# A change to a kernel

A Trainium2 kernel in Tile. Each change is traced through the code before it is run; then its result is given, and at the end why.

## The reference

~~~python
import math
import jax, jax.numpy as jnp
from jax import lax
import numpy as np
D_MODEL = 1024
BATCH = 1
SEQ = 1024
DEPTH = 2
N_MIXERS = 2
N_HEADS = 16
HEAD_DIM = D_MODEL // N_HEADS
CONV_WIDTH = 3
BRANCHES = ((128, 1), (512, 4), (2048, 16))
NUM_BUCKETS = 32
MAX_DISTANCE = 2048
D_FF = ((8 * D_MODEL // 3 + 255) // 256) * 256
EPS = 1e-6
NEG_INF = -1e30
kernel_name = "hybrid_shortconv_dilated_attn_swiglu"
def rms_norm(x, g):
    xf = x.astype(jnp.float32)
    y = xf * lax.rsqrt(jnp.mean(xf * xf, axis=-1, keepdims=True) + EPS)
    return (y * g.astype(jnp.float32)).astype(x.dtype)
def t5_bucket(dist):
    exact = NUM_BUCKETS // 2
    df = jnp.maximum(dist, 1).astype(jnp.float32)
    large = exact + (jnp.log(df / exact) / math.log(MAX_DISTANCE / exact)
                     * (NUM_BUCKETS - exact)).astype(jnp.int32)
    large = jnp.minimum(large, NUM_BUCKETS - 1)
    return jnp.where(dist < exact, dist, large)
def short_conv_mixer(h, w_in, conv_k, w_out):
    b, c, u = jnp.split(h @ w_in, 3, axis=-1)
    y = lax.conv_general_dilated(
        c * u, conv_k[:, None, :].astype(u.dtype),
        window_strides=(1,), padding=[(CONV_WIDTH - 1, 0)],
        dimension_numbers=("NWC", "WIO", "NWC"),
        feature_group_count=D_MODEL)
    return (b * y) @ w_out
def dilated_branch(q, k, v, rel_bias, window, dilation):
    bsz, seq, nh, dh = q.shape
    blk = window // dilation
    L = seq // dilation
    nb = -(-L // blk)
    Lp = nb * blk
    def sub(t):
        t = t.reshape(bsz, L, dilation, nh, dh).transpose(0, 2, 1, 3, 4)
        t = jnp.pad(t, ((0, 0), (0, 0), (0, Lp - L), (0, 0), (0, 0)))
        return t.reshape(bsz, dilation, nb, blk, nh, dh)
    def with_prev(t):
        prev = jnp.pad(t, ((0, 0), (0, 0), (1, 0), (0, 0), (0, 0), (0, 0)))[:, :, :-1]
        return jnp.concatenate([prev, t], axis=3)
    qb = sub(q)
    kk = with_prev(sub(k))
    vv = with_prev(sub(v))
    s = jnp.einsum("brnqhd,brnkhd->brnhqk", qb, kk,
                   preferred_element_type=jnp.float32) * (HEAD_DIM ** -0.5)
    qi = jnp.arange(blk)[:, None]
    ki = jnp.arange(2 * blk)[None, :]
    rel = qi + blk - ki
    band = (rel >= 0) & (rel <= blk)
    valid_start = (jnp.arange(nb)[:, None, None] > 0) | (ki >= blk)[None]
    mask = band[None] & valid_start
    bias = rel_bias[t5_bucket(jnp.clip(rel, 0) * dilation)]
    s = s + bias.transpose(2, 0, 1).astype(jnp.float32)
    s = jnp.where(mask[:, None], s, NEG_INF)
    lse = jax.nn.logsumexp(s, axis=-1)
    p = jnp.exp(s - lse[..., None])
    o = jnp.einsum("brnhqk,brnkhd->brnqhd", p.astype(v.dtype), vv,
                   preferred_element_type=jnp.float32)
    o = o.reshape(bsz, dilation, Lp, nh, dh)[:, :, :L]
    o = o.transpose(0, 2, 1, 3, 4).reshape(bsz, seq, nh, dh)
    lse = lse.transpose(0, 1, 2, 4, 3).reshape(bsz, dilation, Lp, nh)[:, :, :L]
    lse = lse.transpose(0, 2, 1, 3).reshape(bsz, seq, nh)
    return o, lse
def dilated_attention_mixer(h, w_qkv, w_out, rel_bias):
    bsz, seq, _ = h.shape
    qkv = (h @ w_qkv).reshape(bsz, seq, 3, N_HEADS, HEAD_DIM)
    q, k, v = qkv[:, :, 0], qkv[:, :, 1], qkv[:, :, 2]
    outs, lses = [], []
    for window, dilation in BRANCHES:
        o, l = dilated_branch(q, k, v, rel_bias, window, dilation)
        outs.append(o)
        lses.append(l)
    alpha = jax.nn.softmax(jnp.stack(lses, axis=0), axis=0)
    o = jnp.sum(alpha[..., None] * jnp.stack(outs, axis=0), axis=0)
    return o.reshape(bsz, seq, D_MODEL).astype(h.dtype) @ w_out
def swiglu(h, w_gate, w_up, w_down):
    return (jax.nn.silu(h @ w_gate) * (h @ w_up)) @ w_down
def setup_inputs(seed: int = 0) -> dict:
    key = jax.random.key(seed)
    ks = jax.random.split(key, 14)
    n_conv = (DEPTH + 1) // 2
    n_attn = DEPTH // 2
    f32 = jnp.float32
    nrm = lambda k, shape, scale: jax.random.normal(k, shape, f32) * scale
    return {
        "x": nrm(ks[0], (BATCH, SEQ, D_MODEL), 1.0),
        "mix_norm": 1.0 + nrm(ks[1], (DEPTH, D_MODEL), 0.05),
        "ffn_norm": 1.0 + nrm(ks[2], (DEPTH, D_MODEL), 0.05),
        "final_norm": 1.0 + nrm(ks[3], (D_MODEL,), 0.05),
        "conv_w_in": nrm(ks[4], (n_conv, D_MODEL, 3 * D_MODEL), D_MODEL ** -0.5),
        "conv_kernel": nrm(ks[5], (n_conv, CONV_WIDTH, D_MODEL), CONV_WIDTH ** -0.5),
        "conv_w_out": nrm(ks[6], (n_conv, D_MODEL, D_MODEL), D_MODEL ** -0.5),
        "attn_w_qkv": nrm(ks[7], (n_attn, D_MODEL, 3 * D_MODEL), D_MODEL ** -0.5),
        "attn_w_out": nrm(ks[8], (n_attn, D_MODEL, D_MODEL), D_MODEL ** -0.5),
        "rel_bias": nrm(ks[9], (NUM_BUCKETS, N_HEADS), 0.2),
        "ffn_w_gate": nrm(ks[10], (DEPTH, D_MODEL, D_FF), D_MODEL ** -0.5),
        "ffn_w_up": nrm(ks[11], (DEPTH, D_MODEL, D_FF), D_MODEL ** -0.5),
        "ffn_w_down": nrm(ks[12], (DEPTH, D_FF, D_MODEL), D_FF ** -0.5),
    }
def reference(x, mix_norm, ffn_norm, final_norm, conv_w_in, conv_kernel, conv_w_out,
              attn_w_qkv, attn_w_out, rel_bias, ffn_w_gate, ffn_w_up, ffn_w_down):
    for i in range(DEPTH):
        h = rms_norm(x, mix_norm[i])
        j = i // N_MIXERS
        if i % N_MIXERS == 0:
            x = x + short_conv_mixer(h, conv_w_in[j], conv_kernel[j], conv_w_out[j])
        else:
            x = x + dilated_attention_mixer(h, attn_w_qkv[j], attn_w_out[j], rel_bias)
        h = rms_norm(x, ffn_norm[i])
        x = x + swiglu(h, ffn_w_gate[i], ffn_w_up[i], ffn_w_down[i])
    return rms_norm(x, final_norm)
_drawn_inputs = setup_inputs
def setup_inputs(seed=0):
    import zlib
    import numpy as np
    out = dict(_drawn_inputs(seed))
    spreads = {}
    factors = {'rel_bias': 3.245}
    for name, (base, spread) in spreads.items():
        noise = np.random.default_rng([zlib.crc32(name.encode()), seed]).standard_normal(out[name].shape)
        drawn = base * np.exp(spread * noise) if base else spread * noise
        out[name] = __import__('jax').numpy.asarray(drawn.astype(out[name].dtype))
    for name, factor in factors.items():
        out[name] = (out[name] * factor).astype(out[name].dtype)
    return out
~~~

## The kernel

This version passes the check below. Parts that the changes do not touch are left out, as marked.

~~~python
import math
from contextlib import ExitStack
import numpy as np
import concourse.bass as bass
import concourse.tile as tile
from concourse import bass_isa, mybir
from concourse._compat import with_exitstack
F32 = mybir.dt.float32
F32R = mybir.dt.float32r
AF = mybir.ActivationFunctionType
ALU = mybir.AluOpType
PSUM = bass.MemoryType.PSUM
DRAM = bass.MemoryType.DRAM
S = 1024
D = 1024
DF = 2816
H = 16
KT = D // 128
FT = DF // 128
HALF = 512
NPAIR = H // 2
# ... lines 22 to 24 left out
MAXDIST = 2048
WINOGRAD = (1, 2, 6, 5, 7, 3, 4)
def paired(pairs, chunk, tiles):
    order = [f for c in range(0, pairs, chunk) for a in range(2) for f in range(2 * c + a, 2 * (c + chunk), 2)]
# ... lines 29 to 34 stand in the diff
A1, E1 = 23, 31
A2, E2 = 95, 7
N1, N2 = A1 * E1, A2 * E2
L1 = 15 * A1 + 16
# ... lines 39 to 63 left out
def view(t, off, dims):
    return bass.AP(tensor=t.tensor, offset=t.offset + off, ap=[t.ap[0]] + [list(d) for d in dims])
@with_exitstack
def trunk(ctx: ExitStack, tc: tile.TileContext, x, gains_in, cwi, ck, cwo, wqkv, wo, relb,
          wg, wu, wd, oneh, ident, out):
    nc = tc.nc
    consts = ctx.enter_context(tc.tile_pool(name="consts", bufs=1))
    pages = ctx.enter_context(tc.tile_pool(name="pages", bufs=1))
    psum = ctx.enter_context(tc.tile_pool(name="psum", bufs=8, space=PSUM))
    dram = ctx.enter_context(tc.tile_pool(name="dram", bufs=1, space=DRAM))
    ctx.enter_context(tc.manual_schedule())
    def page(name, dt=F32):
        return pages.tile([128, 1024], dt, name=name, tag="page", bufs=PAGES)
    scope = {}
    def half_page(name, dt=F32):
        return scope["pool"].tile([128, 512], dt, name=name, tag="half", bufs=scope["halves"])
    def bank():
        return psum.tile([128, 512], F32, name="bank", tag="bank")
    def half(h):
        return slice(h * HALF, (h + 1) * HALF)
    gains = consts.tile([128, 5, KT], F32)
    taps = consts.tile([128, KT, 3], F32)
    ones = consts.tile([128, 128], F32)
    eye = consts.tile([128, 128], F32)
# ... lines 88 to 94 stand in the diff
                t = page("w", F32R)
                dst = t[:, :w], t[:, HALF:HALF + w]
            else:
# ... lines 98 to 104 stand in the diff
    combos = {}
    def load_raw(upto):
        while raw_state[0] < min(upto + 1, len(raw_src)):
            i = raw_state[0]
            raw_tile[i] = page("raw")
            nc.sync.dma_start(raw_tile[i][:, :raw_src[i].shape[1]], raw_src[i])
            raw_state[0] += 1
    def get_raw(i, ahead=2):
        load_raw(i + ahead)
        return raw_tile[i]
    def ensure(upto):
        while op_state[0] < min(upto + 1, len(ops)):
            made[op_state[0]] = ops[op_state[0]][1]()
            op_state[0] += 1
    def take(key, ahead=1):
        i = op_state[1]
        assert ops[i][0] == key, (ops[i][0], key)
        ensure(i + ahead)
        op_state[1] += 1
        return made.pop(i)
    def add_slab(key, src):
# ... lines 126 to 132 stand in the diff
            eng.tensor_tensor(out=c, in0=a, in1=b, op=op)
            return c
# ... lines 135 to 171 stand in the diff
        for u in range(nu):
            rows = ((0, 1), (2, 5), (3, 6), (4, 7))[u] if u < 4 else (2 * u, 2 * u + 1)
# ... lines 174 to 183 stand in the diff
            for n in range(0, KT, 4):
# ... lines 185 to 203 stand in the diff
    add_ffn(1)
    def product(w, ks, acts, banks):
        whi, wlo = w
        n = len(ks)
        for i, k in enumerate(ks):
            ahi, alo = acts[k]
            a = slice(i * 128, (i + 1) * 128)
            first, last = i == 0, i == n - 1
# ... lines 212 to 218 left out
    def run(*gens):
        for _ in zip(*gens):
            pass
        for g in gens:
            for _ in g:
                pass
# ... lines 225 to 231 left out
    X = [None] * KT
    class Norm:
        def __init__(self, gi):
            self.g = gi
            self.h = {}
            self.acc = self.rstd = None
# ... lines 238 to 250 left out
        def add(self, k):
            hi, lo = page("h_hi", F32R), page("h_lo", F32R)
            nc.scalar.activation(hi, X[k], AF.Identity, scale=self.gain(k))
            nc.vector.scalar_tensor_tensor(lo, X[k], self.gain(k), hi, op0=ALU.mult, op1=ALU.subtract)
            self.h[k] = (hi, lo)
            self.square(k)
        def stats(self, c0, c1):
            w = c1 - c0
            nt = w // 128
            b = bank()
# ... lines 261 to 267 stand in the diff
            for p0 in range(0, nt, 4):
                n = min(4, nt - p0)
                diag = half_page("diag")
                nc.vector.tensor_tensor(out=view(diag, 0, [[128, n], [1, 128]]),
                                        in0=view(eye, 0, [[0, n], [1, 128]]),
                                        in1=view(r, p0, [[1, n], [0, 128]]), op=ALU.mult)
# ... lines 274 to 283 left out
    def bias_tables():
# ... lines 285 to 304 left out
        nc.vector.tensor_tensor(out=d, in0=d, in1=m, op=ALU.subtract)
        nc.scalar.activation(d, d, AF.Exp)
        nc.scalar.activation(d, d, AF.Ln, bias=1.0)
        nc.vector.tensor_tensor(out=b2, in0=m, in1=d, op=ALU.add)
        nc.gpsimd.dma_start(tables[:, 0:G0], t[0][:H, :G0])
# ... lines 310 to 316 stand in the diff
                          for q in range(pairs) for m in range(1, 8)}
# ... lines 318 to 323 stand in the diff
            return self.b[m][k]
        def hi(self, m, k, t, eng=nc.vector):
# ... lines 326 to 333 stand in the diff
                nc.tensor.matmul(b, hi[:, a], bhi, start=start and k == 0, stop=False, skip_group_check=True)
                nc.tensor.matmul(b, hi[:, a], blo, start=False, stop=False, skip_group_check=True)
                nc.tensor.matmul(b, lo[:, a], bhi, start=False, stop=k == n - 1, skip_group_check=True)
        def save(self, b):
            t = half_page("part")
            nc.scalar.activation(t, b, AF.Copy)
            return t
        def add(self, t, b):
            nc.vector.tensor_tensor(out=t, in0=t, in1=b, op=ALU.add)
            return t
        def bank(self):
            b = bank()
            self.banks.add(b.tensor.name)
            return b
        def fresh(self, v, name):
            return half_page(name) if v.tensor.name in self.banks else v
        def first(self, u):
            d = self.st[u]
            if "q" in d:
                self.add(d["u1"], d.pop("q"))
            return d["u1"]
# ... lines 355 to 387 left out
        def store(self, q, c, g):
            if q >= self.pairs:
                nc.gpsimd.dma_start(self.plain[2 * q + c[0]][:, half(c[1])], g)
                return
            self.quads[q, c] = g
            if c != (0, 1):
# ... lines 394 to 403 stand in the diff
            for n in ns:
                X[n] = page("x")
                nc.sync.dma_start(X[n], self.source[n])
        def feed(self, c):
            tiles = None
            for m in WINOGRAD + (None,):
                new = None
                if m:
                    new = [half_page("hin") for k in range(self.chunk)]
# ... lines 413 to 419 stand in the diff
                tiles, last = new, m
                if m:
                    self.b[m] = [None] * self.chunk
                    yield
# ... lines 424 to 429 left out
        def down(self, c, n, feed):
            p, r = {}, {}
            later = {2: (1,), 6: (3,), 5: (4,), 7: (6,), 3: (5,), 4: (7,)}
            def add(n, h, b):
                nc.vector.tensor_tensor(out=X[n][:, half(h)], in0=X[n][:, half(h)], in1=b, op=ALU.add)
            for m in WINOGRAD:
                for k in (n, n + 2):
                    if m == 1:
                        p[k] = bank()
                    if m == 5:
# ... lines 440 to 449 stand in the diff
            self.base = op_state[1]
            last = self.nu - 1
            def filled(n):
                start(n)
                if self.order[n][0] == last and n >= self.at(last, 2) - self.base:
                    ensure(self.base + n + 2)
                    next(feed, None)
# ... lines 457 to 462 stand in the diff
                self.down(c, 0, feed)
                feed = self.feed(c + self.chunk) if c + self.chunk < self.pairs else self.feed_last()
                self.down(c, 4, feed)
# ... lines 466 to 473 stand in the diff
            nc.vector.scalar_tensor_tensor(lo, t, self.norm.gain(n), hi, op0=ALU.mult, op1=ALU.subtract)
        def squares(self, ns, h):
            for n in ns:
                self.norm.square(n, h * HALF, h * HALF + HALF, eng=nc.gpsimd)
        def operands(self):
            gain, stt = self.norm.gain, nc.vector.scalar_tensor_tensor
            a, b = half(0), half(1)
            for k in range(4):
                self.operand(1, k, k, X[k][:, a])
            yield
            for k in range(4):
                self.operand(2, k, 4 + k, X[4 + k][:, a])
            yield
# ... lines 487 to 501 stand in the diff
            for lo in los:
# ... lines 503 to 522 stand in the diff
            nc.gpsimd.tensor_copy(cols(p, 1, 31), cols(self.g[t, h], 448, 31))
            nc.gpsimd.tensor_copy(cols(p, 0, 1), cols(self.g[t, 0], 479, 1) if h else zcol)
# ... lines 525 to 602 stand in the diff
            super().__init__(i, norm, FT, FFN_PAIRS, FFN_CHUNK, FT, spill)
            self.f, self.xg, self.xd, self.gate = {}, {}, {}, {}
        def scaled(self, n, h, t, x=None):
            rstd = self.norm.rstd[:, half(h)]
            if x is None:
                nc.vector.scalar_tensor_tensor(t, X[n][:, half(h)], self.norm.gain(n), rstd, op0=ALU.mult, op1=ALU.mult)
# ... lines 609 to 611 left out
        def first_half(self):
            lo = None
            for k in range(KT):
# ... lines 615 to 619 left out
                lo = nxt
                yield
            lo()
        def gained(self, n):
# ... lines 624 to 626 left out
            if n >= 4:
                self.xd[n - 4] = X[n - 4][:, half(1)]
                eng = nc.vector if n == KT - 1 else nc.gpsimd
                eng.tensor_tensor(out=self.xd[n - 4], in0=t, in1=self.xg[n - 4], op=ALU.subtract)
        def second_half(self):
            tt = lambda eng, out, a, b, op: eng.tensor_tensor(out=out, in0=a, in1=b, op=op)
            lo = lambda: None
            rstd = self.norm.rstd[:, half(1)]
# ... lines 635 to 637 left out
            for k in range(4):
# ... lines 639 to 643 left out
                lo = nxt
# ... lines 645 to 660 left out
            lo = lambda: None
            for k in range(4):
# ... lines 663 to 666 left out
                lo = nxt
# ... lines 668 to 676 left out
            X[:] = [None] * KT
        def out(self, u, c, v):
            if u % 2 == 0:
                g = self.gate[u, c] = self.fresh(v, "gate")
                nc.scalar.activation(g, v, AF.Silu)
# ... lines 682 to 688 stand in the diff
                if n == 0:
                    next(stats)
                    last_step()
                    ensure(self.at(2, 2))
                elif n == 1:
                    run(stats)
# ... lines 695 to 709 left out
            key = ("d", self.key)
# ... lines 711 to 716 left out
    def by_columns(key, ks, acts, pieces, each, between, wide=4, ahead=1):
# ... lines 718 to 734 left out
    def into_ffn(i, norm):
        sw = Swiglu(i, norm)
        pre = []
        def step(k):
            next(pre[0], None)
            sw.gained(k)
# ... lines 741 to 765 left out
    def load_bias(h):
        t = scope["pool"].tile([128, L1 + L2], F32, name="bias", tag="bias", bufs=2)
        base = tables.offset + h * G3
        for r4 in range(4):
            nc.sync.dma_start(t[32 * r4:32 * r4 + 32, 0:L1],
                              bass.AP(tensor=tables.tensor, offset=base + A1 * r4, ap=[[4 * A1, 4], [1, 8], [1, L1]]))
        nc.sync.dma_start(t[:, L1:L1 + L2], bass.AP(tensor=tables.tensor, offset=base + G0,
# ... lines 773 to 782 stand in the diff
        def class_dst(t, h):
            return view(t, h * HALF, [[128, 4], [32, 4], [1, 32]])
        def to_blocks(dst, src):
            for h in range(2):
                nc.scalar.activation(view(dst, h * HALF, [[128, 4], [8, 16], [1, 8]]),
                                     view(src, h * HALF, [[8, 4], [32, 16], [1, 8]]), AF.Copy)
        parts = {}
        def qkv(p, first=False):
            parts[p] = {}
# ... lines 792 to 812 stand in the diff
                    yield from product(w, range(KT), norm.h, {HALVES[h]: b})
                    held.append((part, h, b))
# ... lines 815 to 825 stand in the diff
            QS[p] = page("qa", F32R), page("qb", F32R)
            QLO[p] = page("ql", F32R)
            KB[p] = page("kba", F32R), page("kbb", F32R)
            (ka, kb), (qa, qb) = KS[p], QS[p]
            sub = lambda out, a, b: nc.vector.tensor_tensor(out=out, in0=a, in1=b, op=ALU.subtract)
            copy = lambda out, a: nc.scalar.activation(out, a, AF.Copy)
            for h in range(2):
# ... lines 833 to 841 left out
                copy(qb[0:64, s], q[64:128])
                yield
                sub(QLO[p][0:64, s], q[0:64], qa[0:64, s])
                sub(QLO[p][64:128, s], q[64:128], qb[64:128, s])
# ... lines 846 to 863 stand in the diff
            kb, q2 = KB[p][a], QLO[p][part]
            bias = st["bias"]
            lf, lh, ld, lp = page("lf"), half_page("lh"), page("ld"), page("lp")
            st.update(lf=lf, lh=lh, ld=ld, lp=lp)
            def mm(o, k, u, qoff, qdims):
                k = k[:, u * 128:u * 128 + 128]
                nc.tensor.matmul(o, k, view(qs, qoff, qdims), start=True, stop=False)
                nc.tensor.matmul(o, k[part], view(q2, qoff, qdims), start=False, stop=True)
# ... lines 872 to 893 left out
            for j in range(0, 8, 2):
# ... lines 895 to 906 left out
                step = blk(j + 2) - blk(j + 1) if n == 2 else 8
# ... lines 908 to 934 left out
            def mm(ih, off, dims, u, rhs, first=False, last=False):
                nc.tensor.matmul(view(acc[ih], off, dims), vx[:, u, 64 * a:64 * a + 128], rhs,
                                 start=first, stop=last)
# ... lines 938 to 975 left out
        def slot(n, dense, ndense, late=0):
# ... lines 977 to 998 left out
            for i in range(8):
# ... lines 1000 to 1002 left out
                if i >= late:
                    other(1)
                    used += 1
            run(sc)
            run(pv)
            if a == 1 and p + 1 < NPAIR:
# ... lines 1009 to 1018 stand in the diff
                    if a == 1:
                        run(extra)
                    if n < H:
                        live[n] = new
                        run(softmax(new))
                other(left * (i + 1) // 8 - left * i // 8)
            run(extra)
        def load_attended(ps):
            raw = {p: page("oin") for p in ps}
# ... lines 1028 to 1049 left out
        for i, _ in enumerate(qkv(0, first=True)):
# ... lines 1051 to 1055 left out
        for p in range(NPAIR):
            last = p == NPAIR - 1
# ... lines 1058 to 1071 left out
            raw_tile[i] = page("raw")
        raw_state[0] = 5
        half_of = lambda t, src, h: nc.sync.dma_start(t[:, half(h)], src[:, half(h)])
        raw = lambda i, h: half_of(raw_tile[i], raw_src[i], h)
# ... lines 1076 to 1096 left out
    with tc.tile_pool(name="first", bufs=1) as scope["pool"]:
        scope["halves"] = 20
        conv = Conv(Norm(0))
        sw, group1, *rest = into_ffn(0, Norm(2))
        conv.mix(group1)
        norm = Norm(1)
# ... lines 1103 to 1108 left out
    with tc.tile_pool(name="second", bufs=1) as scope["pool"]:
        scope["halves"] = 8
        acts = attention(norm)
    with tc.tile_pool(name="third", bufs=1) as scope["pool"]:
# ... lines 1113 to 1115 left out
        norm = Norm(4)
        def final(key, ks, hid):
            pieces = ((0, HALF), (HALF, 768), (768, S))
            def finish(i, ns, rstd, on_pool):
                s = slice(*pieces[i])
                for n in ns:
                    eng = nc.gpsimd if on_pool(n) else nc.vector
# ... lines 1123 to 1146 left out
def layouts(i):
    def tiles(w):
        k, n = w.shape
        return w.reshape(k // 128, 128, n // 128, 128).transpose(2, 1, 0, 3).reshape(n // 128, 128, k)
    def rows(w, pairs, chunk):
        k = w.shape[0] // 128
# ... lines 1153 to 1158 stand in the diff
        x=x, gains=cols(gains),
# ... lines 1160 to 1166 stand in the diff
        ffn_w_down=np.stack([rows(w, FFN_PAIRS, FFN_CHUNK) for w in i["ffn_w_down"]]),
        one_hot=bucket_rows(), identity=np.eye(128, dtype=np.float32),
    )
def kernel(**inputs):
    import concourse.bacc as bacc
    from concourse.bass_utils import run_bass_kernel_spmd
# ... lines 1173 to 1185 left out
~~~

## The check

Each version is built for the chip and then run in the instruction-level simulator with its race detector on. The run must end, and the outputs must be finite and agree with the reference within bounds. A version can fail by a data race, a semaphore race, a deadlock, NaN or inf, wrong values, a read of memory that it has not written, or a refusal by the build. The simulator fills memory that was never written with NaN and refuses most reads of bytes that still belong to an earlier tile. Tile gives a tile its slot at its first write; tiles of one tag take their slots in the order in which the code first writes them, while other ready work may be reordered; a deadlock over slots is found when the kernel is built.

## Change 1, to the kernel above

~~~diff
--- before.py
+++ after.py
@@ -29,6 +29,7 @@
     return order + list(range(2 * pairs, tiles))
 FFN_PAIRS, FFN_CHUNK = 9, 3
 CONV_PAIRS, CONV_CHUNK = 2, 2
+CONV = "conv"
 PAGES = 41
 SOFT = 4
 FIN0 = 2
@@ -88,7 +89,7 @@
     eps = consts.tile([128, 1], F32)
     scratch = consts.tile([128, 1], F32)
     zcol = consts.tile([128, 2, 1], F32)
-    def split(src, dst=None):
+    def split(src, dst=None, eng=nc.vector):
         w = src.shape[1]
         if dst is None:
             if w <= HALF:
@@ -98,7 +99,7 @@
                 dst = page("w_hi", F32R)[:, :w], page("w_lo", F32R)[:, :w]
         hi, lo = dst
         nc.scalar.activation(hi, src, AF.Copy)
-        nc.vector.tensor_tensor(out=lo, in0=src, in1=hi, op=ALU.subtract)
+        eng.tensor_tensor(out=lo, in0=src, in1=hi, op=ALU.subtract)
         return hi, lo
     raw_src, raw_tile, raw_state = [], {}, [0]
     ops, made, op_state = [], {}, [0, 0]
@@ -126,7 +127,7 @@
         i = len(raw_src)
         raw_src.append(src)
         ops.append((key, lambda: split(get_raw(i)[:, :src.shape[1]])))
-    def add_pair(u, rows, w, eng, upto):
+    def add_pair(u, rows, w, eng, upto, low=()):
         t = {}
         def combo(a, b, op):
             c = half_page("combo")[:, :w]
@@ -135,37 +136,40 @@
         def raw(m, n, h):
             load_raw(upto(m))
             return raw_tile[rows[n]][:, h * w:h * w + w]
-        def sums():
-            t[5] = combo(raw(6, 1, 0), raw(6, 1, 1), ALU.add)
-            t[6] = combo(t[5], raw(6, 0, 0), ALU.subtract)
         def summed(m):
             if m not in t:
                 if m == 7:
                     t[7] = combo(raw(7, 0, 0), raw(7, 1, 0), ALU.subtract)
                 elif m == 3:
-                    t[3] = combo(raw(3, 0, 1), t.pop(6), ALU.subtract)
+                    t[3] = combo(raw(3, 0, 1), t[6], ALU.subtract)
                 else:
                     t[5] = combo(raw(6, 1, 0), raw(6, 1, 1), ALU.add)
                     t[6] = combo(t[5], raw(6, 0, 0), ALU.subtract)
             return t[m]
         def part(m):
-            return split(summed(m) if m == 6 else (summed(m), t.pop(m))[0])
+            if m in (1, 2, 4):
+                src = raw(m, *{1: (0, 0), 2: (0, 1), 4: (1, 1)}[m])
+            else:
+                src = summed(m) if m == 6 else (summed(m), t.pop(m))[0]
+            return split(src, None, nc.gpsimd if m in low else nc.vector)
         combos[u] = summed
-        make = {
-            1: lambda: split(raw(1, 0, 0)), 2: lambda: split(raw(2, 0, 1)),
-            6: lambda: part(6), 5: lambda: part(5), 7: lambda: part(7), 4: lambda: split(raw(4, 1, 1)),
-            3: lambda: part(3),
-        }
-        return {m: (("m", u, m), f) for m, f in make.items()}
-    def unit_order(nu):
-        order = [(0, 1), (1, 1), (0, 2), (1, 2), (2, 1), (2, 2), (3, 1), (0, 6), (3, 2), (0, 7), (0, 5), (0, 4), (0, 3),
-                 (1, 6), (1, 5), (1, 7), (2, 6), (1, 4), (1, 3), (2, 5), (2, 7), (3, 6), (2, 4), (2, 3),
-                 (3, 5), (3, 7), (4, 1), (4, 2), (3, 4), (3, 3)]
+        return {m: (("m", u, m), lambda m=m: part(m)) for m in WINOGRAD}
+    def unit_order(nu, conv):
+        order = [(0, 1), (1, 1), (0, 2), (1, 2), (2, 1), (2, 2), (3, 1)]
+        if conv:
+            order += [(0, 6), (1, 6), (3, 2)] + [(u, m) for m in (7, 5, 4, 3) for u in (0, 1)]
+            order += [(2, 6), (2, 5), (2, 7)]
+        else:
+            order += [(0, 6), (3, 2), (0, 7), (0, 5), (0, 4), (0, 3), (1, 6), (1, 5), (1, 7), (2, 6), (1, 4), (1, 3),
+                      (2, 5), (2, 7)]
+        order += [(3, 6), (2, 4), (2, 3), (3, 5), (3, 7), (4, 1), (4, 2), (3, 4), (3, 3)]
         for u in range(4, nu - 1):
             order += [(u, 6), (u, 5), (u, 7), (u + 1, 1), (u + 1, 2)]
-            if u < nu - 2:
+            if conv or u < nu - 2:
                 order += [(u, 4), (u, 3)]
         u = nu - 1
+        if conv:
+            return order + [(u, m) for m in (6, 5, 7, 4, 3)]
         return order + [(u, 6), (u - 1, 4), (u, 5), (u, 7), (u - 1, 3), (u, 4), (u, 3)]
     def add_units(key, nu, column):
         units, slabs, base = [], {}, len(raw_src)
@@ -174,10 +178,12 @@
             for n in range(2):
                 slabs[rows[n]] = column(u, n)
             ahead = {0: (2, 5), 1: (3, 7), 2: (4, 7), 3: (4, 9)}.get(u, (2 * u + 3, 2 * u + 3))
-            units.append(add_pair((key, u), [base + r for r in rows], HALF, nc.vector,
-                                  lambda m, a=ahead: base + a[m > 2]))
+            units.append(add_pair((key, u), [base + r for r in rows], HALF,
+                                  nc.gpsimd if key == CONV and u < 2 else nc.vector,
+                                  lambda m, a=ahead: base + a[m > 2],
+                                  {0: (5, 4), 1: (2, 5, 4), 2: (1, 2)}.get(u, ()) if key == CONV else ()))
         raw_src.extend(slabs[r] for r in range(2 * nu))
-        ops.extend(units[u][m] for u, m in unit_order(nu))
+        ops.extend(units[u][m] for u, m in unit_order(nu, key == CONV))
     def add_down(key, w, pairs, chunk, last):
         for c in range(0, pairs, chunk):
             cols = slice(c * 256, (c + chunk) * 256)
@@ -185,19 +191,23 @@
                 r = len(raw_src)
                 raw_src.extend(w[n + b][:, cols] for b in range(4))
                 two = [add_pair((key, c, n + b), (r + b, r + b + 1), chunk * 128, nc.gpsimd,
-                                lambda m, r=r: r + (3, 3, 6, 6, 4, 4, 5)[m - 1]) for b in (0, 2)]
+                                lambda m, r=r: r + (3, 3, 6, 6, 4, 4, 5)[m - 1],
+                                (1, 2, 6) if key == CONV and n == 0 else ()) for b in (0, 2)]
                 ops.extend(t[m] for m in WINOGRAD for t in two)
         for n in range(KT):
             add_slab(last + (n,), w[n][:, pairs * 256:])
     def add_ffn(i):
         add_units(i, FT, lambda u, n: (wg, wu)[u % 2][i][u - u % 2 + n])
         add_down(i, wd[i], FFN_PAIRS, FFN_CHUNK, ("d", i))
-    add_units("ci", 3 * KT // 2, lambda u, n: cwi[(1, 2, 0)[u % 3] * KT + u // 3 * 2 + n])
-    add_down("ci", cwo, CONV_PAIRS, CONV_CHUNK, ("co", 1))
+    add_units(CONV, 3 * KT // 2, lambda u, n: cwi[(1, 2, 0)[u % 3] * KT + u // 3 * 2 + n])
+    add_down(CONV, cwo, CONV_PAIRS, CONV_CHUNK, ("co", 1))
     add_ffn(0)
     for p in range(NPAIR):
-        for part in (1, 0, 2):
+        for part in (1, 0):
             add_slab(("qkv", p, part), wqkv[part * KT + p])
+        if p == 0 or p % 2 and p < NPAIR - 1:
+            for j in range(2):
+                add_slab(("v", (p + 1) // 2, j), wqkv[2 * KT + (p + 1) // 2 * 2 + j])
     for g in range(2):
         for n in range(KT):
             add_slab(("ao", g, n), wo[n][:, g * 512:(g + 1) * 512])
@@ -261,7 +271,7 @@
             for t in range(nt):
                 nc.tensor.matmul(b[:, t:t + 1], self.acc[:, c0 + 128 * t:c0 + 128 * t + 128], ones[:, 0:1],
                                  start=True, stop=True)
-            r = consts.tile([128, KT], F32, name="r", tag="r", bufs=2)
+            r = self.r = consts.tile([128, KT], F32, name="r", tag="r", bufs=2)
             nc.scalar.activation(r[:, :nt], b[:, :nt], AF.Sqrt, scale=1.0 / D, bias=eps)
             nc.vector.reciprocal(r[:, :nt], r[:, :nt])
             diags = []
@@ -310,7 +320,7 @@
         nc.gpsimd.dma_start(tables[:, G0:G3], t[1][:H, :N2])
     class Strassen:
         def __init__(self, key, norm, nu, pairs, chunk, tiles, source):
-            self.key, self.norm, self.nu, self.order = key, norm, nu, unit_order(nu)
+            self.key, self.norm, self.nu, self.order = key, norm, nu, unit_order(nu, key == CONV)
             self.pairs, self.chunk, self.tiles, self.source = pairs, chunk, tiles, source
             self.b = {m: [None] * 4 for m in range(1, 8)}
             self.parts = {(q, m): dram.tile([128, HALF], F32, name=f"part_{key}_{q}_{m}")
@@ -318,6 +328,8 @@
             self.plain = {f: dram.tile([128, S], F32, name=f"plain_{key}_{f}") for f in range(2 * pairs, tiles)}
             self.st, self.quads, self.hid = {}, {}, {}
             self.banks = set()
+            self.ahead = 2
+            self.slow = ((0, chunk - 1),)
         def page(self, m, k):
             p = page("b", F32R)
             self.b[m][k] = p[:, :HALF], p[:, HALF:]
@@ -326,8 +338,8 @@
             hi, lo = self.page(m, k)
             nc.scalar.activation(hi, t, AF.Copy)
             return lambda: eng.tensor_tensor(out=lo, in0=t, in1=hi, op=ALU.subtract)
-        def mm(self, u, m, b, start=False, ahead=2):
-            hi, lo = take(("m", (self.key,) + u, m), ahead)
+        def mm(self, u, m, b, start=False, ahead=None):
+            hi, lo = take(("m", (self.key,) + u, m), ahead or self.ahead)
             n = len(self.b[m])
             for k, (bhi, blo) in enumerate(self.b[m]):
                 a = slice(k * 128, k * 128 + 128)
@@ -394,10 +406,18 @@
                 nc.gpsimd.dma_start(self.parts[q, {(0, 0): 1, (1, 0): 2, (1, 1): 3}[c]], g)
                 return
             b11, b12, b21, b22 = (self.quads.pop((q, d)) for d in ((0, 0), (0, 1), (1, 0), (1, 1)))
-            t = {m: half_page("sum") for m in (4, 5, 6, 7)}
-            for m, a, b, op in ((5, b12, b11, ALU.subtract), (7, b22, b12, ALU.subtract),
-                                (6, t[7], b11, ALU.add), (4, b21, t[6], ALU.subtract)):
+            t = {}
+            def make(m, a, b, op):
+                t[m] = half_page("sum")
                 nc.gpsimd.tensor_tensor(out=t[m], in0=a, in1=b, op=op)
+            make(7, b22, b12, ALU.subtract)
+            yield
+            make(5, b12, b11, ALU.subtract)
+            yield
+            make(6, t[7], b11, ALU.add)
+            yield
+            make(4, b21, t[6], ALU.subtract)
+            yield
             for m in t:
                 nc.gpsimd.dma_start(self.parts[q, m], t[m])
         def load_x(self, *ns):
@@ -413,7 +433,7 @@
                     for k in range(self.chunk):
                         nc.sync.dma_start(new[k], self.parts[c + k, m])
                 if tiles:
-                    lows = [self.hi(last, k, t, nc.gpsimd if c == 0 and k == 2 else nc.vector)
+                    lows = [self.hi(last, k, t, nc.gpsimd if (c, k) in self.slow else nc.vector)
                             for k, t in enumerate(tiles)]
                     for lo in lows:
                         lo()
@@ -440,10 +460,15 @@
                         r[k] = bank()
                     b = bank() if m == 2 else r[k] if m in (3, 5) else p[k]
                     self.mm((c, k), m, b, m in (1, 2, 5), 4)
-                    add(*{1: (k, 0), 2: (k, 0), 6: (k, 1), 5: (k + 1, 1), 7: (k + 1, 1), 3: (k, 1), 4: (k + 1, 0)}[m], b)
+                    add(k + (m in (5, 7, 4)), int(m in (6, 5, 7, 3)), b)
                 next(feed, None)
                 if c == n == 0:
                     self.load_x(*later.get(m, ()))
+                    self.rest(m)
+        def idle(self, n):
+            pass
+        def rest(self, m):
+            pass
         def at(self, u, m):
             return self.base + self.order.index((u, m))
         def run(self, start, hooks={}):
@@ -457,6 +482,7 @@
                 if self.order[n] == (last, 7):
                     self.load_x(0, 2)
                     ensure(self.at(last, 3) + 6)
+                self.idle(n)
             feed = self.feed(0)
             self.products(filled, hooks)
             for c in range(0, self.pairs, self.chunk):
@@ -466,8 +492,9 @@
             run(feed)
     class Conv(Strassen):
         def __init__(self, norm):
-            super().__init__("ci", norm, 3 * KT // 2, CONV_PAIRS, CONV_CHUNK, KT, x)
+            super().__init__(CONV, norm, 3 * KT // 2, CONV_PAIRS, CONV_CHUNK, KT, x)
             self.c, self.g, self.y, self.waiting = {}, {}, {}, []
+            self.ready = False
         def operand(self, m, k, n, t):
             hi, lo = self.page(m, k)
             nc.scalar.activation(hi, t, AF.Identity, scale=self.norm.gain(n))
@@ -487,15 +514,18 @@
             t3, t2 = [half_page("t3") for k in range(4)], [half_page("t2") for k in range(4)]
             for k in range(4):
                 nc.scalar.activation(t3[k], X[k][:, b], AF.Identity, scale=gain(k))
+            for m in (6, 7, 3):
+                combos[CONV, 0](m)
             lo = None
             for k in range(4):
                 stt(t3[k], X[4 + k][:, b], gain(4 + k), t3[k], op0=ALU.mult, op1=ALU.subtract)
                 stt(t2[k], X[k][:, a], gain(k), t3[k], op0=ALU.mult, op1=ALU.add)
                 nxt = self.hi(6, k, t2[k])
-                self.squares((4 + k,), 0)
                 if lo:
                     lo()
                 lo = nxt
+                if k == 1:
+                    yield
             lo()
             yield
             los = [self.hi(7, k, t3[k]) for k in range(4)]
@@ -503,20 +533,21 @@
                 lo()
             yield
             for k in range(4):
-                nc.vector.tensor_tensor(out=X[k][:, b], in0=X[k][:, b], in1=X[k][:, a], op=ALU.subtract)
+                eng = nc.gpsimd if k == 3 else nc.vector
+                eng.tensor_tensor(out=X[k][:, b], in0=X[k][:, b], in1=X[k][:, a], op=ALU.subtract)
             yield
             for k in range(4):
                 self.operand(5, k, k, X[k][:, b])
-            yield
             for k in range(4):
                 stt(t2[k], X[4 + k][:, a], gain(4 + k), t2[k], op0=ALU.mult, op1=ALU.subtract)
+            yield
             los = [self.hi(4, k, t2[k]) for k in range(4)]
             for lo in los:
                 lo()
             yield
             for k in range(4):
                 self.operand(3, k, 4 + k, X[4 + k][:, b])
-            X[:] = [None] * KT
+            X[:4] = [None] * 4
         def pad(self, t, h):
             p = scope["pool"].tile([128, 64], F32, name="pad", tag="pad", bufs=4)
             cols = lambda t, off, n: view(t, off, [[32, 2], [1, n]])
@@ -525,78 +556,119 @@
             return p
         def conv(self, t, j, h):
             g, p, y = self.g[t, h], self.pad(t, h), half_page("y")
+            if h:
+                del self.g[t, 0], self.g[t, 1]
             tap = lambda i: taps[:, j, i:i + 1]
             nc.scalar.activation(y, g, AF.Identity, scale=tap(2))
+            yield 0
             for i, w in ((1, 32), (0, 64)):
                 for o, a in ((y[:, w:], g[:, :HALF - w]), (y[:, :w], p[:, 64 - w:])):
                     nc.vector.scalar_tensor_tensor(o, a, tap(i), o, op0=ALU.mult, op1=ALU.add)
-            nc.vector.tensor_tensor(out=y, in0=y, in1=self.norm.rstd[:, half(h)], op=ALU.mult)
+            eng = nc.gpsimd if j < KT - 2 else nc.vector
+            eng.tensor_tensor(out=y, in0=y, in1=self.norm.rstd[:, half(h)], op=ALU.mult)
             self.y[t, h] = y
-        def out(self, u, c, v, ready=False):
-            if self.waiting is not None and not ready:
-                self.waiting.append((u, c, v))
-                return
+            yield 4
+        def work(self, u, c, v):
             q, part = divmod(u, 3)
             t, h = c
             if part == 0:
                 self.c[c] = self.fresh(v, "c")
                 nc.vector.tensor_tensor(out=self.c[c], in0=v, in1=self.norm.acc[:, half(h)], op=ALU.mult)
+                yield 1
             elif part == 1:
                 g = self.g[c] = self.c.pop(c)
                 nc.vector.tensor_tensor(out=g, in0=g, in1=v, op=ALU.mult)
+                yield 1
                 if h == 0:
-                    self.conv(t, 2 * q + t, 0)
+                    yield from self.conv(t, 2 * q + t, 0)
                 if (t, 0) in self.g and (t, 1) in self.g:
-                    self.conv(t, 2 * q + t, 1)
-                    del self.g[t, 0], self.g[t, 1]
+                    yield from self.conv(t, 2 * q + t, 1)
             else:
                 y = self.y.pop(c)
                 nc.vector.tensor_tensor(out=y, in0=y, in1=v, op=ALU.mult)
-                self.store(q, c, y)
+                yield 1
+                for _ in self.store(q, c, y):
+                    yield 0
+        def step(self, upto):
+            while self.waiting and (upto is None or upto > 0):
+                cost = next(self.waiting[0], None)
+                if cost is None:
+                    self.waiting.pop(0)
+                elif upto is not None:
+                    if cost == 0:
+                        return
+                    upto -= cost
+        def idle(self, n):
+            if self.order[n] == (self.nu - 2, 3):
+                self.early_down(6)
+            if self.ready:
+                self.step(2)
+        def early_down(self, m):
+            for n in (0, 2):
+                combos[CONV, 0, n](m)
+        def rest(self, m):
+            if m == 1:
+                self.early_down(7)
+            self.step(2 if m in (1, 2, 6) else None)
+        def out(self, u, c, v):
+            self.waiting.append(self.work(u, c, v))
         def mix(self, group1):
             norm = self.norm
             prep = self.operands()
             stats = norm.stats(0, S)
+            late = [(k, h) for h in range(2) for k in range(4, KT)]
             def start(n):
                 if n == 0:
                     next(prep)
                     ensure(self.at(2, 2))
                 elif n == 1:
+                    next(prep)
+                elif n == 2:
                     ensure(self.at(3, 1))
                     next(prep)
                 elif n == 3:
                     ensure(self.at(0, 6))
+                    combos[CONV, 1](6)
+                    combos[CONV, 1](7)
+                    next(prep)
+                    ensure(self.at(1, 6))
                     self.squares(range(4), 1)
                 elif n == 4:
                     ensure(self.at(0, 7))
                     next(prep)
-                elif n == 5:
+                elif n == 7:
+                    ensure(self.at(1, 7))
                     next(prep)
-                    self.squares(range(4, KT), 1)
+                    ensure(self.at(1, 5))
                 elif n == 8:
                     next(prep)
-                    ensure(self.at(0, 3))
-                elif n == 9:
-                    next(prep)
+                    ensure(self.at(1, 4))
+                elif n == 11:
+                    self.first(1)
                     next(prep, None)
-                elif n == 10:
-                    ensure(self.at(1, 6))
+                    ensure(self.at(1, 3))
+                elif n == 18:
+                    self.ahead = 3
+                for _ in range({7: 1, 9: 2, 11: 2, 12: 3}.get(n, 0)):
+                    k, h = late.pop(0)
+                    self.squares((k,), h)
+                    if h:
+                        X[k] = None
             def gather():
                 for u in range(1, 4):
-                    self.first(u)
+                    if "q" in self.st[u]:
+                        self.first(u)
                 next(stats)
             def spread():
                 run(stats)
                 nc.scalar.activation(norm.acc, norm.rstd, AF.Square)
-                for o in self.waiting:
-                    self.out(*o, ready=True)
-                self.waiting = None
+                self.ready = True
             self.base = op_state[1]
             ensure(self.at(0, 1))
             next(prep)
             ensure(self.at(0, 2))
             self.squares(range(4), 0)
-            self.run(start, {(0, 4): gather, (0, 3): spread})
+            self.run(start, {(2, 6): gather, (2, 7): spread})
             group1("co", self.plain, self.hid)
     class Swiglu(Strassen):
         def __init__(self, i, norm):
@@ -682,7 +754,7 @@
                 return
             g = self.gate.pop((u - 1, c))
             nc.vector.tensor_tensor(out=g, in0=v, in1=g, op=ALU.mult)
-            self.store(u // 2, c, g)
+            run(self.store(u // 2, c, g))
         def feed_forward(self, stats, last_step, after, final=None):
             prep = []
             def start(n):
@@ -773,10 +845,11 @@
                                                     ap=[[A2, 4], [1, 32], [1, L2]]))
         return t
     odram = [dram.tile([128, 1024], F32, name=f"odram{n}") for n in range(NPAIR)]
+    vdram = [dram.tile([2, 128, 8, 256], F32, name=f"vdram{g}") for g in range(NPAIR // 2)]
     def blk(j):
         return (j // 4) * HALF + (j % 4) * 8
     def attention(norm):
-        KS, KB, QS, QLO, VT, VB = {}, {}, {}, {}, {}, {}
+        KS, KB, QS, QLO, wv = {}, {}, {}, {}, []
         vx = scope["pool"].tile([128, 16, 192], F32, name="vx", tag="vx", bufs=1)
         nc.vector.memset(vx[:, :, 64:128], 1.0)
         in_class = lambda t, off=0: view(t, off, [[32, 4], [128, 4], [1, 32]])
@@ -792,21 +865,13 @@
             held = []
             def evacuate(part, h, b):
                 rstd = norm.rstd[:, half(h)]
-                if part == 2:
-                    if h == 0:
-                        VT[p] = page("vt")
-                    nc.vector.tensor_tensor(out=class_dst(VT[p], h), in0=in_class(b), in1=in_class(rstd), op=ALU.mult)
-                    if h == 1:
-                        VB[p] = page("vb")
-                        to_blocks(VB[p], VT[p])
-                    return
                 t = parts[p][part, h] = half_page("kq")
                 if part == 1:
                     nc.vector.tensor_tensor(out=class_dst(t, 0), in0=in_class(b), in1=in_class(rstd), op=ALU.mult)
                 else:
                     nc.vector.scalar_tensor_tensor(t, b, 0.125, rstd, op0=ALU.mult, op1=ALU.mult)
             stats = None
-            for part in (1, 0, 2):
+            for part in (1, 0):
                 w = take(("qkv", p, part))
                 for h in range(2):
                     b = bank()
@@ -815,11 +880,44 @@
                     if first and (part, h) in ((0, 0), (0, 1)):
                         stats = stats or norm.stats(0, S)
                         next(stats, None)
-                    if not first or part == 2 or (part, h) == (0, 1):
+                    if not first or (part, h) == (0, 1):
                         for e in held:
                             evacuate(*e)
                         held.clear()
                     yield
+            if first:
+                yield from value_tiles(0, 0)
+            n = p - 1
+            if first or n < NPAIR - 2:
+                yield from value_tiles(0 if first else n // 2 + 1, 1 if first else n % 2)
+        def value_tiles(g, j):
+            if j == 0:
+                wv[:] = [take(("v", g, i), 1 - i) for i in range(2)]
+            for b4 in range(4):
+                t = 4 * j + b4
+                b = bank()[:, :256]
+                for k in range(KT):
+                    (hi, lo), (whi, wlo) = norm.h[k], wv[k // 4]
+                    a, c = slice(t * 128, t * 128 + 128), slice(k % 4 * 256, k % 4 * 256 + 256)
+                    nc.tensor.matmul(b, hi[:, a], whi[:, c], start=k == 0, stop=False)
+                    nc.tensor.matmul(b, hi[:, a], wlo[:, c], start=False, stop=False)
+                    nc.tensor.matmul(b, lo[:, a], whi[:, c], start=False, stop=k == KT - 1)
+                    if k % 2:
+                        yield
+                v = half_page("v")[:, :256]
+                nc.scalar.activation(v, b, AF.Identity, scale=norm.r[:, t:t + 1])
+                vd = vdram[g]
+                nc.scalar.dma_start(bass.AP(vd.tensor, vd.offset + 128 * 2048 + b4 * 32 * 2048 + j * 1024,
+                                            [[256, 4], [2048, 32], [1, 256]]), v)
+                for a in range(4):
+                    nc.scalar.dma_start(bass.AP(vd.tensor, vd.offset + (a * 32 + b4 * 8) * 2048 + j * 1024,
+                                                [[256, 4], [2048, 8], [1, 256]]), v[32 * a:32 * a + 32])
+                yield
+        def load_values(p):
+            for o in range(2):
+                src = vdram[p // 2][o][:, :, p % 2 * 128:p % 2 * 128 + 128]
+                for a in range(2):
+                    nc.scalar.dma_start(vx[:, 8 * o:8 * o + 8, 128 * a:128 * a + 64], src[:, :, 64 * a:64 * a + 64])
         def split_kq(p):
             t = parts[p]
             KS[p] = page("ka", F32R), page("kb", F32R)
@@ -846,18 +944,6 @@
                 yield
             to_blocks(KB[p][0], ka)
             to_blocks(KB[p][1], kb)
-        def transposes(p):
-            v, vb = VT.pop(p), VB.pop(p)
-            for g in range(4):
-                b = bank()
-                for i in range(4):
-                    u = 4 * g + i
-                    src = (vb if u < 8 else v)[:, u % 8 * 128:u % 8 * 128 + 128]
-                    nc.tensor.transpose(b[:, i * 128:(i + 1) * 128], src, eye)
-                for a in range(2):
-                    nc.scalar.activation(vx[:, 4 * g:4 * g + 4, 128 * a:128 * a + 64],
-                                         view(b, 64 * a, [[128, 4], [1, 64]]), AF.Copy)
-                yield
         def scores(p, a, st):
             ks, qs = KS[p][a], QS[p][a]
             part = slice(64 * a, 64 * a + 64)
@@ -1009,10 +1095,10 @@
                 extra = split_kq(p + 1)
             if a == 0 and p:
                 extra = finish(p - 1)
-            turned = transposes(p) if a == 0 and n < H else iter(())
+            if a == 0 and n < H:
+                load_values(p)
             left = max(ndense - used, 0)
             for i in range(8):
-                next(turned, None)
                 if a == 1 or i < FIN0 or i > SOFT:
                     next(extra, None)
                 if i == SOFT:
@@ -1153,6 +1239,7 @@
         return tiles(w).reshape(-1, 128, k, 128)[:, :, paired(pairs, chunk, k)].reshape(-1, 128, w.shape[0])
     def cols(v):
         return v.reshape(-1, KT, 128).transpose(2, 0, 1)
+    values = i["attn_w_qkv"][0][:, 2 * D:].reshape(2, 4, 128, 4, 256).transpose(3, 0, 2, 1, 4).reshape(8, 128, 1024)
     x = i["x"][0].T.reshape(D, 2, 32, 16).transpose(0, 1, 3, 2).reshape(KT, 128, S)
     gains = np.concatenate([i["mix_norm"], i["ffn_norm"], i["final_norm"][None]], 0)
     return dict(
@@ -1160,7 +1247,7 @@
         conv_w_in=tiles(i["conv_w_in"][0]),
         conv_kernel=i["conv_kernel"][0].reshape(3, KT, 128).transpose(2, 1, 0),
         conv_w_out=rows(i["conv_w_out"][0], CONV_PAIRS, CONV_CHUNK),
-        attn_w_qkv=tiles(i["attn_w_qkv"][0]), attn_w_out=tiles(i["attn_w_out"][0]),
+        attn_w_qkv=np.concatenate([tiles(i["attn_w_qkv"][0][:, :2 * D]), values], 0), attn_w_out=tiles(i["attn_w_out"][0]),
         rel_bias=i["rel_bias"],
         ffn_w_gate=np.stack([tiles(w) for w in i["ffn_w_gate"]]),
         ffn_w_up=np.stack([tiles(w) for w in i["ffn_w_up"]]),
~~~

### Trace

1. The hunks in order:
 - `CONV = "conv"` becomes a name, and `split` gains `eng`.
 - `add_pair` gains `low`; combinations go through `summed`, and `t[6]` is kept.
 - `unit_order(nu, conv)` gets a conv order, used by `add_units` and `Strassen`.
 - `add_down` passes `low`; value slabs get the key `("v", g, j)`.
 - `stats` stores `self.r`.
 - `store` becomes a generator; `slow`, `ahead`, `idle` and `rest` are new.
 - `add` in `down` gets a formula for its indices.
 - `operands` has new yield points, and `X[:4]` is dropped instead of all of `X`.
 - `conv`/`work`/`step` make the mixer's output lazy, and `mix` has a new schedule.
 - `Swiglu` calls `run(self.store(...))`.
 - `vdram`, `value_tiles` and `load_values` replace `VT`, `VB` and `transposes`.
 - The host packs `values`.

2. Conv order, `nu` = 12. The opening has 7 entries, then 3, then 8, then 3, then 9: 30. The loop over u = 4..10 adds 7 each (49), and the tail adds 5. The sum is 84 = 12·7, each pair once. The FFN branch spells out its old list. `add_units` and `Strassen.order` call the same function, so `take`'s key assertion holds.

3. Are the operands of `b[m]` made before use? The yields of `operands` are: b1; b2; half of b6; rest of b6; b7; the X subtraction; b5 with t2; b4; then b3 and the end. The calls are: before `run`, then n = 0, 1, 2, 3, 4, 7, 8, 11, which is nine. Indices: (0,6) is 7, (0,7) is 10, (0,5) is 12, (0,4) is 14, (0,3) is 16. b6 is complete at n=2, b7 at 3, b5 at 7, b4 at 8, b3 at 11. Each precedes its use.

4. Lifetime of `X`. `late` holds eight entries and pops 1+2+2+3 = 8. `X[k] = None` happens only on h=1, first at n=11, and there `next(prep, None)` has already emitted operand 3 from X[4..7]. The subtraction into `X[k][:, b]` (n=4) follows `squares(range(4), 1)` (n=3) and the t3 reads. Moving k=3 to gpsimd uses SBUF pages only. All squares are emitted by n=12; `gather` calls `next(stats)` at (2,6), index 18. Closed.

5. `summed`: could a popped combination be wanted again? m=6 always precedes 5 and 3 in both orders, and 6 is no longer popped, so `t[6]` exists for m=3. m=5 is popped once and not requested later. The early `combos[CONV, 0](m)` for 6, 7, 3 fills `t`, and `part` pops 7 and 3. `combos[CONV, 0, n]` for n in 0, 2 are keys that `add_down` made. Closed.

6. Page pressure at 41 slots. Does `filled(n)` come before product n? The feed sets `self.b[3]` to None on its sixth step, reached at (last, 3) in both orders; if `filled` came first, product (last, 3) would read None. So it follows the product. At n=8 the live pages are 24 b, 4 X, `acc`, raws 1–7 (7), and ops 9–13 (5): 41; the two new ops release raw1 and raw5 in turn, but each only after it has written its own page, so the first waits for product 9 to release op 9. At n=11: 28 b, 4 X, `acc`, raws 2, 3, 4, 6, 7 (5), ops 12–15 (4), which is 42, one more than the 41 slots. Then (0,3) and (1,3) want more.

7. Do these requests close a cycle? The last b3 page waits for the release of op 12 and the split of (0,3) for that of op 13; their matmuls are on TensorE and their operands are already made. They stall ScalarE only until TensorE has done product 13. A cycle would need product 12 or 13 to wait on later ScalarE work, such as a bank copy; the lines of `products` are left out. Nothing printed shows one, but this is tight.

8. Lazy outputs. `work` calls `conv(t, j, 1)` only once `(t, 0)` and `(t, 1)` are both in `self.g`, so `conv(t, j, 0)` precedes `conv(t, j, 1)`. `pad` reads `self.g[t, 0]` before the `del`. Do stores precede the feed? `pairs` = 2, so parts come from units 0–5, while the feed starts at (11,2); two cost units per product drain them earlier. Unit 11's `plain` stores are emitted by `idle` and, at the latest, by `rest` in `down(0, 0)`, before `feed_last` and `group1`. How many PSUM banks sit in `waiting` until index 20 depends on lines left out.

9. `store` as a generator: the plain path emits its DMA and returns; `work` iterates it and `Swiglu` drains it with `run`. The order 7, 5, 6, 4 keeps `t[7]` before 6 and `t[6]` before 4. The new `add` formula gives (k,0), (k,0), (k,1), (k+1,1), (k+1,1), (k,1), (k+1,0) for 1, 2, 6, 5, 7, 3, 4, as before.

10. Value layout. `values` index is 2g+j, row i, column kk·256+c, for weight row (4j+kk)·128+i and column 256g+c; the code reads `wv[k // 4]` at `k % 4 * 256`. Old block u≥8: token 128(4h+b)+32a+i went to block 4h+a, partition 32b+i. New: v partition 32a+i of tile t=4j+b4 goes to `vd[1, 32·b4+i, 4j+a]`. Equal. Old block u<8: token 512h+128b+32a+8A+c went to block 4h+A, partition 32a+8b+c; new: `vd[0, 32a+8·b4+c, 4j+A]`. Equal. All 128 partitions and eight blocks of each half are written by j=0 and j=1 before they are read.

11. Schedule of values. `qkv(0)` makes g=0 both halves; `qkv(1)` and `qkv(2)` make g=1; 3, 4 make g=2; 5, 6 make g=3. Pair p needs g = p//2, so each is made in a `qkv` no later than its first pair's. Slabs are queued at p=0, 1, 3, 5, matching the takes. `norm.r` is a [128, 8] column per token tile, set in `stats` before `value_tiles`. The sum is in PSUM, read by ScalarE; the DMA reads SBUF, as the Trainium skill's PSUM page requires. `load_values` follows `run(pv)`, and vx columns 64–127 keep the ones.

12. DRAM ordering: does the `vdram` read wait for its writes? The Trainium skill's DMA page says one queue does not order two DMAs; the completion must be waited on. `vdram` is a Tile tile, so the access patterns on its tensor carry that dependency, as for `tables`.

13. The riskiest new access is the reload of `vx` from `vdram`; the equal mappings of step 10 and the tracked tile close it. What stays open is slot pressure in pages and banks, with no cycle shown. The forecast is a pass, with deadlock the leading alternative.

Verdict before the run: it passes the check (chance of passing: 70 in 100).

### Result

The version passed the check.

## Why change 1 passed

A near version gave wrong values:

~~~text
output 0 (1, 1024, 1024): relative error 7.808e-02 (under 2e-2 is asked for); farthest at (0, 3, 111): 0.14633092284202576 for -1.3249200582504272
~~~

From that version to this one:

~~~diff
--- before.py
+++ after.py
@@ -911,5 +911,5 @@
                                             [[256, 4], [2048, 32], [1, 256]]), v)
                 for a in range(4):
-                    nc.scalar.dma_start(bass.AP(vd.tensor, vd.offset + (b4 * 32 + a * 8) * 2048 + j * 1024,
+                    nc.scalar.dma_start(bass.AP(vd.tensor, vd.offset + (a * 32 + b4 * 8) * 2048 + j * 1024,
                                                 [[256, 4], [2048, 8], [1, 256]]), v[32 * a:32 * a + 32])
                 yield
~~~

The easiest place to break is the DRAM address that now does the work of `class_dst` and `to_blocks` for the values. Keys still go through both: `class_dst` puts token 512h+128b+32a+i at column 128a+32b+i of the half page for h, and `to_blocks` then moves token 512h+128b+32a+8A+c to block 4h+A, position 32a+8b+c. Values must land on that same partition, or the softmax weight of one key multiplies another key's value. In `value_tiles`, b is `b4`, so `(a * 32 + b4 * 8) * 2048` is the right row offset.

The near version wrote `(b4 * 32 + a * 8) * 2048`, swapping the two. Of the 16 pairs of `a` and `b4`, the 4 with `a` equal to `b4` stay right and 12 move. The swap only permutes rows: each element of that half of `vdram` is still written once, so there is no NaN and no unwritten read, only finite wrong values. That fits the message, relative error 7.808e-02 against 2e-2. The other half, written from `vd.offset + 128 * 2048`, was the same in both versions.

The deciding rule comes from the code: keys and values of a block must share one order. No skill page is needed for it.

The trace in hindsight. The forecast was right. Step 10 decided it: it derived partition 32a+8b+c from the removed code and found the same row in the new DMA, which is exactly where the near version differs. Step 6 inferred the order of `filled` from the feed, and step 7 left the bank copies open, because the lines of `products` are left out; step 8 left the bank count open for the same reason; step 12 rested on Tile tracking hand-built access patterns on `vdram`. The pass settles these doubts for the build and the simulator: no slot cycle was found, and no race was reported on the reload. A chip run is not run.

To carry over. When an on-chip reordering is replaced by DMA addresses, compose the old views index by index and compare the result with the new row offset, using unequal values of the loop indices, since a swap leaves the equal ones right. Check it against the order that the matching operand, here the keys, still has.
